# A change to a kernel

A Trainium2 kernel in raw Bass. Each change is traced through the code before it is run; then its result is given, and at the end why.

## The inputs

From the reference program:

~~~python
D_MODEL = 1024
BATCH = 1
SEQ = 256
DEPTH = 2
SC_GROUPS = 8
SC_WIDTH = 512
SC_WIDTH_CONV = 3
CF_GROUPS = 8
CF_WIDTH = 512
CF_WIDTH_CONV = 31
EV_IN = 3 * SC_WIDTH + 2 * CF_WIDTH
EV_OUT_IN = SC_WIDTH + CF_WIDTH
LRU_HEADS = 8
LRU_WIDTH = 512
LRU_BLOCK = LRU_WIDTH // LRU_HEADS
LRU_CONV = 4
LRU_C = 8.0
DIL_PATTERNS = ((128, 1), (512, 4), (2048, 16))
N_DIL_GROUPS = len(DIL_PATTERNS)
DIL_HEADS = 4
DIL_HEAD_DIM = 64
DIL_OUT = DIL_HEADS * DIL_HEAD_DIM
DIL_QKV = N_DIL_GROUPS * DIL_OUT
ATTN_BLOCK = 128
OD_IN = 2 * LRU_WIDTH + 3 * DIL_QKV
OD_OUT_IN = LRU_WIDTH + DIL_OUT
D_FF = 2816
FFN_CONV = 3
N_EVEN = (DEPTH + 1) // 2
N_ODD = DEPTH // 2
EPS = 1e-6
N_HEADS = 8
HEAD_DIM = 128
N_KV_HEADS = 2
Q_PER_KV = N_HEADS // N_KV_HEADS
ATTN_WIDTH = N_HEADS * HEAD_DIM
KV_WIDTH = N_KV_HEADS * HEAD_DIM
IDX_HEADS = 8
IDX_DIM = 64
TOPK_MAX = 256
Q_BLOCK = 128
ROPE_THETA = 500000.0
ROPE_FRACTION = 4
SSD_EXPAND = 2
SSD_INNER = SSD_EXPAND * D_MODEL
SSD_GROUPS = 4
def setup_inputs(seed=0):
    out = dict(first_inputs(seed))
    for name, value in second_inputs(seed + 1).items():
        if name != "x":
            out[name + "_2"] = value
    return out
def setup_inputs(seed=0):
    import zlib
    import numpy as np
    out = dict(_drawn_inputs(seed))
    spreads = {}
    factors = {'ev_cf_conv_b': 2.984,
     'ev_cf_ln_b': 5.711,
     'od_lru_ba': 8.0,
     'od_lru_bx': 8.0,
     'od_q_norm_g': 7.817,
     'od_k_norm_g': 8.0,
     'ffn_conv_b': 5.003,
     'norm_mix_w_2': 2.769,
     'ssd_conv_b_2': 7.348,
     'ssd_norm_w_2': 5.156,
     'norm_ffn_w_2': 3.585,
     'ffn_conv_b_2': 7.187,
     'norm_final_w_2': 8.061,
     'ssd_d_2': 4.177}
    for name, (base, spread) in spreads.items():
        noise = np.random.default_rng([zlib.crc32(name.encode()), seed]).standard_normal(out[name].shape)
        drawn = base * np.exp(spread * noise) if base else spread * noise
        out[name] = __import__('jax').numpy.asarray(drawn.astype(out[name].dtype))
    for name, factor in factors.items():
        out[name] = (out[name] * factor).astype(out[name].dtype)
    return out
~~~

## The kernel

This version passes the check below. Parts that the changes do not touch are left out, as marked.

~~~python
from contextlib import ExitStack
import numpy as np
import concourse.bass as bass
from concourse import mybir
F32 = mybir.dt.float32
F32R = mybir.dt.float32r
BF16 = mybir.dt.bfloat16
ALU = mybir.AluOpType
ACT = mybir.ActivationFunctionType
AX_X = mybir.AxisListType.X
P = 128
T = 256
D = 1024
DC = D // P
RING = 4
WSLOTS = 3
ROUND_AHEAD, SPLIT_AHEAD = 3, 2
KC = 8
HALF = KC * P
WIDE = 2 * T
# ... lines 21 to 24 left out
NC4 = SC // P
# ... lines 26 to 29 left out
DIL_G, DIL_H, DIL_D = 3, 4, 64
DIL_W = DIL_G * DIL_H * DIL_D
FF = 2816
FC = FF // P
DOWN_GROUPS = ((0, 8), (8, 8), (16, 6))
HID = 14
UP_CHUNKS = range(HID), range(HID, FC)
# ... lines 37 to 43 stand in the diff
XCH = XI // P
SH, SG, SN = 32, 4, 128
XBC = XI + 2 * SG * SN
XBC_CH = XBC // P
SSD_TAPS = 4
ROPE_THETA, ROPE_FRACTION = 500000.0, 4
IN_SPLITS = (NH * HD, NKV * HD, NKV * HD, IH * ID, ID, IH, XI, XBC, SH, D, D)
FIRST = [("ev_cf", 4), ("ev_sc", 4), ("ev_b", 2), ("ev_out", 4),
# ... lines 52 to 58 stand in the diff
    where = {}
    for name, n in stages:
        where[name] = at
        at += n
    return where, at
AT, SECOND_AT = starts(FIRST, 0)
AT2, END2 = starts(SECOND, SECOND_AT)
PER_LAYER = END2 - SECOND_AT
# ... lines 67 to 72 stand in the diff
    return [depth(stage, n) for stage, count in FIRST for n in range(count)] + 2 * layer
DEPTH_OF = depths()
def columns(parts):
    where, at = {}, 0
    for name, n in parts:
        where[name] = at
# ... lines 79 to 84 left out
    ("fw0", FFN_TAPS * FC), ("fb0", FC), ("fw1", FFN_TAPS * FC), ("fb1", FC), ("final_g", DC)])
PCOL2, P_LAYER = columns([
    ("mix_g", DC), ("ffn_g", DC), ("ssd_w", SSD_TAPS * XBC_CH), ("ssd_b", XBC_CH), ("ssd_norm", XCH),
    ("ssd_d", XCH), ("dt_bias", 1), ("a_log", 1), ("fw", FFN_TAPS * 2 * FC), ("fb", 2 * FC)])
# ... lines 89 to 95 stand in the diff
class Semaphores:
    pass
class Slab:
    def __init__(self, sems, number):
        self.sems, self.number = sems, number
        self.bank, self.use = number % RING, number // RING
        self.slot, self.turn = number % WSLOTS, number // WSLOTS
        self.depth = DEPTH_OF[number]
        self.width = self.depth * P
    def ahead(self, by):
        return Slab(self.sems, self.number + by) if self.number + by < SLABS else None
# ... lines 107 to 111 left out
    def wait_used(self, eng, half):
        if self.number >= WSLOTS:
            eng.wait_ge(self.sems.lin_done, 2 * (self.number - WSLOTS) + half + 1)
    def wait_hi(self, eng, half):
        eng.wait_ge(self.sems.w_hi, 2 * self.number + half + 1)
    def wait_split(self, eng, half):
        eng.wait_ge(self.sems.w_lo[half], self.number + 1)
    def wait_bank_free(self, eng):
        if self.number >= RING:
            eng.wait_ge(self.sems.bank_free[self.bank], self.use)
    def wait_done(self, eng):
        eng.wait_ge(self.sems.lin_done, 2 * (self.number + 1))
    def wait_released(self, eng):
        eng.wait_ge(self.sems.bank_free[self.bank], self.use + 1)
# ... lines 126 to 136 left out
def build(nc, dram):
    ctx = ExitStack()
    with ctx:
        def sb(name, shape, dtype=F32):
            return ctx.enter_context(nc.sbuf_tensor(name, shape, dtype))
        def psum(name, shape):
            return ctx.enter_context(nc.psum_tensor(name, shape, F32))
        def sem(name):
            return ctx.enter_context(nc.semaphore(name))
# ... lines 146 to 151 left out
        s.lin_done = sem("lin_done")
# ... lines 153 to 179 left out
        s.y_sc_lo = sem("y_sc_lo")
        s.u_lo = sem("u_lo")
# ... lines 182 to 199 left out
        s.ln_mean = sem("ln_mean")
        s.ln_diff = sem("ln_diff")
        s.ln_sq = sem("ln_sq")
        s.ln_var = sem("ln_var")
# ... lines 204 to 206 left out
        s.u_ready = sem("u_ready")
# ... lines 208 to 239 left out
        s.rope_in = sem("rope_in")
        s.rope_done = sem("rope_done")
        s.dt_abs = sem("dt_abs")
        s.dt_e = sem("dt_e")
# ... lines 244 to 324 left out
        def hid_parts(layer, c, n=1):
# ... lines 326 to 341 left out
        small = sb("small", [P, 64])
        sqf = sq[:, :, :].rearrange("p c t -> p (c t)")
        lin = [psum(f"lin{i}", [P, 2, T]) for i in range(RING)]
        stat = psum("stat", [P, 2 * T])
        logit = psum("logit", [P, 4, T])
# ... lines 347 to 354 left out
        first_two = logit[:, :, :].rearrange("p (n h) t -> p n h t", h=2)
        zz = cut(36, 8).rearrange("p (b c) t -> p b c t", b=4)
        prod = cut(34, 2)
        zeros = sb("zeros", [P, T])[:, :]
# ... lines 359 to 374 left out
        q2, k2, v2, qi2, ki2 = cut(0, 8), cut(8, 2), cut(10, 2), cut(12, 4), cut(57, 2)
        xbc = cut(17, XBC_CH)
# ... lines 377 to 386 left out
        dscr = sq[:, 4:8, :]
# ... lines 388 to 397 left out
        def const(name, n=P):
            return cst[:, CCOL[name]:CCOL[name] + n]
        def pcol(name, n=0):
            return par[:, PCOL[name] + n, :]
        def pcol2(l, name, n=0):
            return par[:, P_FIRST + PCOL2[name] + l * P_LAYER + n, :]
        def slab_at(stage, n, l=None):
            return Slab(s, AT[stage] + n if l is None else AT2[stage] + l * PER_LAYER + n)
        def slabs(stage, body, l=None):
# ... lines 407 to 429 left out
        def take_over(eng, stage, half, l=None):
# ... lines 431 to 433 left out
        MERGED = (8, 9, 10, 11, 12, 13, 0, 1)
# ... lines 435 to 437 left out
        def stage_released(eng, stage, l=None):
# ... lines 439 to 442 left out
        block = ctx.enter_context(nc.Block())
# ... lines 444 to 478 left out
        def _(pool):
# ... lines 480 to 509 left out
            def opening(stage, layer, l=None):
                take_over(pool, stage, 1, l)
                for n in range(COUNT[stage]):
                    split_lo(pool, slab_at(stage, n, l).ahead(SPLIT_AHEAD), 0)
                    split_lo(pool, slab_at(stage, n, l).ahead(SPLIT_AHEAD), 1)
                    if n == 0:
                        scaled_lo(MIXER_OPENING[layer], scaled_set(layer))
            def weights(stage, l=None, both=False):
                def body(slab, n, j):
                    split_lo(pool, slab.ahead(SPLIT_AHEAD), 0)
                    if both:
                        split_lo(pool, slab.ahead(SPLIT_AHEAD), 1)
                if both:
                    take_over(pool, stage, 1, l)
                slabs(stage, body, l)
            def ffn(f, n, l=None):
# ... lines 526 to 534 left out
                def up(off, count):
                    def body(slab, n, j):
                        hi, lo = ffn_parts(layer, n)
# ... lines 538 to 540 left out
                        lo_part(pool, lo, prod[:, j % 2:j % 2 + 1, :], hi).then_inc(s.hid_split, 1)
# ... lines 542 to 564 left out
            ffn(0, 2)
            opening("od_lru", 1)
            weights("od_qk", both=True)
            weights("od_v", both=True)
# ... lines 569 to 576 stand in the diff
                    later = slab.ahead(SPLIT_AHEAD)
                    later.wait_split(pool, 1)
                    split_lo(pool, later, 0)
                slabs("xbc", paired_weights, l)
                for u in range(4):
# ... lines 582 to 585 left out
                    raw = acc[:, u % 2, :, :].rearrange("p c (a b) -> p (c a) b", b=P)
                    pool.wait_ge(s.da_out, 4 * l + u + 1)
                    a_hi, a_lo = raw_set(2 + l)
                    pool.tensor_copy(a_hi[out], raw).then_inc(s.a_hi, 1)
                    pool.wait_ge(s.a_hi, 4 * l + u + 1)
                    lo_part(pool, a_lo[out], raw, a_hi[out]).then_inc(s.a_lo, 1)
# ... lines 592 to 594 left out
                def bn_add(g):
                    pool.wait_ge(s.bn_sq, SG * l + g + 1)
                    part = group_squares(g)
                    pool.tensor_tensor(part[:, 0:2, :], part[:, 0:2, :], part[:, 2:4, :], ALU.add).then_inc(s.bn_pre, 1)
# ... lines 599 to 616 left out
        def _(pe):
# ... lines 618 to 621 left out
            def h_op(layer):
                return [tuple(part[:, c, :] for part in scaled_set(layer)) for c in range(DC)]
# ... lines 624 to 627 left out
            def paired_halves(slab, n, pairs, wait_chunk):
# ... lines 629 to 637 left out
                for k in range(last + 1):
                    if wait_chunk is not None:
# ... lines 640 to 646 left out
                mm.then_inc(s.lin_done, 1)
# ... lines 648 to 652 left out
                mm.then_inc(s.lin_done, 1)
            def hid_op(layer, chunks=range(KC)):
                return [tuple(part[:, 0, :] for part in hid_parts(layer, c)) for c in chunks]
            def tile_of(slab, half, k):
                part = slice(k * P, (k + 1) * P)
                return w_hi[slab.slot][:, half, part], w_lo[slab.slot][:, half, part]
            def slab_products(slab, rhs, waits=(None, None), between=None):
                slab.wait_bank_free(pe)
                wait_chunk, wait_rest = waits
                for half in range(2):
                    if half == 1 and between is not None:
                        between()
                    slab.wait_split(pe, half)
                    out = lin[slab.bank][:, half, :]
                    w = [tile_of(slab, half, k) for k in range(len(rhs))]
                    last = len(rhs) - 1
                    if half == 0 and wait_rest is not None:
                        for k, chunk in enumerate(rhs):
                            wait_chunk(k)
                            nc.tensor.matmul(out, w[k][0], chunk[0], start=(k == 0), stop=False)
                            nc.tensor.matmul(out, w[k][1], chunk[0], start=False, stop=False)
                        for k, chunk in enumerate(rhs):
                            wait_rest(k)
                            mm = nc.tensor.matmul(out, w[k][0], chunk[1], start=False, stop=(k == last))
                    else:
                        for k, chunk in enumerate(rhs):
                            if half == 0 and wait_chunk is not None:
# ... lines 680 to 685 stand in the diff
                slab.wait_split(pe, 1)
                for t in range(2):
                    if t == 1 and between is not None:
                        between()
                    out = lin[slab.bank][:, t, :].rearrange("p (a b) -> p a b", a=2)
# ... lines 691 to 695 left out
                mm.then_inc(s.lin_done, 2)
            def wide_products(stage, n, l, tokens, first=True, last=True, wait_chunk=None, between=None):
                slab = slab_at(stage, n, l)
                for half in range(2):
# ... lines 700 to 702 left out
                    for i in range(2):
                        chunk = tokens[2 * half + i]
                        if wait_chunk is not None:
# ... lines 706 to 712 left out
                    mm.then_inc(s.lin_done, 1)
# ... lines 714 to 719 left out
            def products(stage, rhs, l=None, waits=no_waits):
                slabs(stage, lambda slab, n, j: slab_products(slab, rhs, waits if n == 0 else no_waits), l)
# ... lines 722 to 735 left out
            def late_part(slab, rhs, chunks, last, wait_chunk, halves=(0, 1), first=0):
                for half in halves:
                    for k in chunks:
                        if half == 0:
                            wait_chunk(k)
                        mm = passes(lin[slab.bank][:, half, :], tile_of(slab, half, k), rhs[k],
                                    k == first and half == 0, k == last and half == 1)
                    if last in chunks:
                        mm.then_inc(s.lin_done, 1)
# ... lines 745 to 750 left out
                def wait_hi(k):
                    pe.wait_ge(s.h_hi, DC * n + k + 1)
                def wait_lo(k):
                    half = DC // 2
                    if k < half:
                        pe.wait_ge(s.h_lo_p, half * n + k + 1)
                    else:
                        pe.wait_ge(s.h_lo_v, half * n + k - half + 1)
                return wait_hi, wait_lo
            def gained_products(slab, operand, n):
                wait_hi, wait_lo = normed(n)
                def wait_chunk(c):
                    wait_hi(c)
                    wait_lo(c)
                late_products(slab, operand, DC - 2, wait_chunk)
                norm_mean(n)
            def scaled_number(number):
                def wait_hi(k):
                    pe.wait_ge(s.n_hi, DC * number + k + 1)
                def wait_lo(k):
                    half = DC // 2
                    if k < half:
                        pe.wait_ge(s.n_lo_p, half * number + k + 1)
                    else:
                        pe.wait_ge(s.n_lo_v, half * number + k - half + 1)
                return wait_hi, wait_lo
            def scaled(layer):
                return scaled_number(MIXER_OPENING[layer])
# ... lines 779 to 832 left out
            def first_products(rhs):
                wait_hi, wait_lo = normed(0)
                for half in range(2):
# ... lines 836 to 850 left out
                    mm.then_inc(s.lin_done, 1)
# ... lines 852 to 856 left out
            for n in (2, 3):
                slab_products(slab_at("ev_cf", n), h_op(0), scaled(0) if n == 2 else no_waits)
# ... lines 859 to 866 left out
            def ln_mean():
                pe.wait_ge(s.loaded_later, 64)
                for i, c in enumerate(CF_ORDER):
                    pe.wait_ge(s.cf_out, i + 1)
                    mm = nc.tensor.matmul(stat[:, 0:T], const("mean512"), cf_acc[:, c, :], start=(i == 0), stop=(i == NC4 - 1))
                mm.then_inc(s.ln_mean, 1)
            def ln_var():
                for k in range(NC4):
                    if k % 2 == 0:
                        pe.wait_ge(s.ln_sq, k // 2 + 1)
                    mm = nc.tensor.matmul(tr[:, 0:T], const("mean512"), sq[:, k, :],
# ... lines 878 to 910 stand in the diff
            ffn(0, 1)
            gained_products(slab_at("od_lru", 0), raw_op(1), 2)
            slab_products(slab_at("od_lru", 1), raw_op(1))
            for n in (2, 3):
                slab_products(slab_at("od_lru", n), h_op(1), scaled(1) if n == 2 else no_waits)
# ... lines 916 to 939 left out
            def at_logits(u):
                head, t = u // 2, u % 2
                lo = 64 * (head % 2)
# ... lines 943 to 949 left out
            def at_transposes(u):
# ... lines 951 to 956 left out
                for b in range(DIL_G * (t + 1)):
                    where = tr[:, b * P:b * P + P] if b < 4 else stat[:, T + (b - 4) * P:T + (b - 3) * P]
                    mm = nc.tensor.transpose(where, score[:, u % 2, b * P:b * P + P], ident)
                mm.then_inc(s.at_tr, 1)
            def at_values(u):
                head, t = u // 2, u % 2
                lo, nb = 64 * (head % 2), DIL_G * (t + 1)
# ... lines 964 to 990 left out
            for u in range(1, UNITS):
                if u + 2 == 4:
                    slab_at("od_qk", 5).wait_released(pe)
                if u in BESIDE:
                    half, k = BESIDE.index(u) // 2, BESIDE.index(u) % 2 * (NC4 // 2)
                    late_part(od_out[0], out_operand, range(k, k + NC4 // 2), OUT_LAST, wait_out_chunk, (half,))
# ... lines 997 to 1001 left out
            late_part(od_out[1], out_operand, range(NC4), OUT_LAST, wait_out_chunk)
            for slab in od_out[0:2]:
                late_part(slab, out_operand, range(NC4, OUT_LAST + 1), OUT_LAST, wait_out_chunk)
            closing(od_out[2:4], out_operand, None)
# ... lines 1006 to 1012 stand in the diff
                        pe.wait_ge(s.rope_done, 8 * l + 3)
                    else:
# ... lines 1015 to 1026 stand in the diff
                    mm = nc.tensor.transpose(tr[:, t * IH:(t + 1) * IH], dscr[WI_AT:WI_AT + IH, 2, t * P:t * P + P],
                                             ident[WI_AT:WI_AT + IH, WI_AT:WI_AT + IH])
                mm.then_inc(s.wi_tr, 1)
                for n in range(4):
                    slab_products(slab_at("q", n, l), operand)
# ... lines 1032 to 1048 left out
                def xbc_slab(slab, n, j):
# ... lines 1050 to 1052 left out
                    if n == 0:
                        pe.wait_ge(s.rope_done, 8 * l + 8)
# ... lines 1055 to 1066 left out
                def running_sums(c):
                    if c >= 2:
                        pe.wait_ge(s.ssd_exp, SH * l + 2 * c - 2)
                    for i in range(2):
                        head = ident_b[:, 2 * c + i:2 * c + i + 1].to_broadcast([P, P])
# ... lines 1072 to 1188 left out
        def _(act):
            def weights_hi(slab, halves=(0, 1)):
                if slab is None:
                    return
                part = slice(0, slab.width)
                for half in halves:
                    slab.wait_landed(act, half)
                    slab.wait_used(act, half)
                    nc.scalar.activation(w_hi[slab.slot][:, half, part], w_raw[slab.slot][:, half, part], ACT.Copy)\
                        .then_inc(s.w_hi, 1)
            def done(slab):
                slab.wait_done(act)
                weights_hi(slab.ahead(ROUND_AHEAD))
# ... lines 1202 to 1208 left out
            def scaled(number, hi):
                for c in range(DC):
                    written = c if c < DC // 2 else c | 1
                    act.wait_ge(s.n_f32, DC * number + written + 1)
                    nc.scalar.activation(hi[:, c, :], normed_f32(c), ACT.Copy).then_inc(s.n_hi, 1)
# ... lines 1214 to 1287 left out
            first, rest = slice(CCOL["mean1024"], CCOL["mean1024"] + P), slice(CCOL["mean1024"] + P, NCONST)
# ... lines 1289 to 1292 left out
            act.dma_start(cst[:, first], dram["consts"][:, first]).then_inc(s.loaded, 16)
# ... lines 1294 to 1296 left out
            def gained_hi(chunks):
                for c in chunks:
                    act.wait_ge(s.x_loaded[c // 2], 16)
                    nc.scalar.activation(raw_set(0)[0][:, c, :], x[:, c, :], ACT.Identity, scale=pcol("mix_g0", c)).then_inc(s.h_hi, 1)
# ... lines 1301 to 1315 left out
            norm_root(0)
            weights_hi(Slab(s, 2))
            act.dma_start(cst[:, rest], dram["consts"][:, rest]).then_inc(s.loaded_later, 16)
# ... lines 1319 to 1333 stand in the diff
                nc.scalar.activation(cf_sig[:, n, :], out_of(slab, n, 1), ACT.Sigmoid).then_inc(s.cf_sig, 1)
            opening("ev_cf", 0, cf_gate)
            for n in (2, 3):
                done(slab_at("ev_cf", n))
# ... lines 1338 to 1342 left out
            def shifted_copies():
                slab_at("ev_cf", CF_DVE).wait_released(act)
                for j in range(2):
                    of = slice(64 * j, 64 * j + 64)
                    act.dma_start(cf_two[0:64, j, :], u_pad[of, CF_DVE, :]).then_inc(s.cf_shifted, 16)
                    act.dma_start(cf_two[64:P, j, 0:T + 29], u_pad[of, CF_DVE, 1:T + 30]).then_inc(s.cf_shifted, 16)
# ... lines 1349 to 1351 left out
            def sc_copy(n):
# ... lines 1353 to 1355 left out
                nc.scalar.activation(sc_x[:, n, :], lin[slab.bank][:, 1, :], ACT.Copy).then_inc(s.bank_free[slab.bank], 1)
# ... lines 1357 to 1363 left out
            for c in CF_ORDER:
# ... lines 1365 to 1370 left out
                nc.scalar.activation(cf_acc[:, c, :], logit[:, c, :] if c < CF_DVE else tr[:, 0:T], ACT.Identity,
                                     bias=pcol("cf_b", c)).then_inc(s.cf_out, 1)
# ... lines 1373 to 1377 left out
            act.wait_ge(s.ln_var, 1)
# ... lines 1379 to 1444 left out
            def at_exp(u):
                n = DIL_G * (u % 2 + 1) * P
                act.wait_ge(s.at_max, u + 1)
                nc.scalar.activation(score[:, u % 2, 0:n], score[:, u % 2, 0:n], ACT.Exp,
                                     bias=small[:, 16 + u:17 + u], accum_out=small[:, 24 + u:25 + u]).then_inc(s.at_exp, 1)
            def at_copy(u):
                n = DIL_G * (u % 2 + 1) * P
                act.wait_ge(s.at_tr, u + 1)
                first = min(n, 4 * P)
# ... lines 1454 to 1457 left out
            def at_result(u):
                head, t = u // 2, u % 2
                lo = 64 * (head % 2)
# ... lines 1461 to 1484 left out
            ffn(1, 4, lambda c: pcol2(0, "mix_g", c))
            act.wait_ge(s.loaded_later, 64)
            for i in range(3):
# ... lines 1488 to 1507 stand in the diff
                    done(slab_at("q", n, l))
                    rectified(n)
                slab = slab_at("v", 0, l)
                done(slab)
                nc.scalar.activation(v2[:, :, :], lin[slab.bank][:, :, :], ACT.Copy).then_inc(s.bank_free[slab.bank], 1)
                def da_exp(u):
                    n = (u // 2 + 1) * P
                    act.wait_ge(s.da_max, 4 * l + u + 1)
                    for i in range(QPK):
                        ins = nc.scalar.activation(da_score[u % 2][:, i, 0:n], da_score[u % 2][:, i, 0:n], ACT.Exp,
                                                   bias=small[:, 16 + i:17 + i], accum_out=small[:, 24 + i:25 + i])
                    ins.then_inc(s.da_exp, 1)
                def xbc_silu(n):
                    slab_at("xbc", n, l).wait_released(act)
                    nc.scalar.activation(xbc[:, 2 * n:2 * n + 2, :], acc[:, n % 2, :, :], ACT.Silu).then_inc(s.xbc_silu, 1)
                def xbc_conv(slab, n, j):
                    slab.wait_done(act)
                    if n == 1:
                        act.wait_ge(s.dt_chain, DT_LINKS * (l + 1))
                        nc.scalar.activation(cum_parts[0:SH, :], dtb[0:SH, 2, :], ACT.Copy).then_inc(s.cum_hi, 1)
                    if n == 3:
                        act.wait_ge(s.dt_tr, l + 1)
                        nc.scalar.activation(neg_cum_sb[:, :], tr[:, 2 * SH:4 * SH], ACT.Copy, scale=-1.0)
                        nc.scalar.activation(dt_tok_sb[:, :], tr[:, 0:4 * SH], ACT.Copy).then_inc(s.dt_tok, 1)
                    if n >= 2:
                        act.wait_ge(s.xbc_silu, 12 * l + n - 1)
                    for i in range(2):
                        ins = nc.scalar.activation(acc[:, j % 2, i, :], lin[slab.bank][:, i, :], ACT.Identity,
                                                   bias=pcol2(l, "ssd_b", 2 * n + i),
                                                   scale=pcol2(l, "ssd_w", 3 * XBC_CH + 2 * n + i))
# ... lines 1538 to 1546 left out
                def ssd_decay(c):
                    act.wait_ge(s.ssd_seg, XCH * l + c + 1)
                    for head in (2 * c, 2 * c + 1):
                        nc.scalar.activation(decay[:, head % 4, 0:T], logit[:, head % 4, :], ACT.Exp, bias=neg_cum[:, 0, head:head + 1])
                        nc.scalar.activation(decay[:, head % 4, T:T + P], decay[:, head % 4, T:T + P], ACT.Exp,
                                             bias=neg_cum[:, 1, head:head + 1]).then_inc(s.ssd_exp, 1)
# ... lines 1553 to 1632 left out
        def _(dve):
# ... lines 1634 to 1647 left out
            def opening(stage, layer, gain, l=None):
                normalise(2 * layer, MIXER_OPENING[layer], *scaled_set(layer), gain)
                for i in range(2):
                    slab = slab_at(stage, 0, l).ahead(i) if i else slab_at(stage, 0, l)
                    slab.wait_done(dve)
                    tt(first_two[:, i, :, :], lin[slab.bank][:, :, :], std[:, 0, 0:T].unsqueeze(1).to_broadcast([P, 2, T]),
                       ALU.mult).then_inc(s.bank_free[slab.bank], 1)
            def weights(slab, halves=(1,)):
                for half in halves:
                    split_lo(dve, slab.ahead(SPLIT_AHEAD), half)
# ... lines 1658 to 1932 left out
            stt(lru_m[:, :, :], lru_m[:, :, :], 1.0, lru_th[:, :, :], ALU.add, ALU.mult).then_inc(s.lru_m2, 1)
# ... lines 1934 to 1950 left out
            tt(lru_hs[:, :, :], lru_hs[:, :, :], lru_gate[:, :, :], ALU.mult).then_inc(s.lru_y, 1)
# ... lines 1952 to 1964 left out
            dve.wait_ge(s.att_hi, 1)
            lo_part(nc.vector, raw_set(1)[1][:, NC4:NC4 + 2, :], acc[:, 0, :, :], raw_set(1)[0][:, NC4:NC4 + 2, :]).then_inc(s.att_lo, 1)
            take_over(dve, "od_out", 1)
# ... lines 1968 to 2001 stand in the diff
                        dve.wait_ge(s.dt_e, l + 1)
                        softplus_ratio(ch, mag, (adt, cum))
                    elif n < 3:
# ... lines 2005 to 2012 left out
                def index_scores(t, half):
# ... lines 2014 to 2018 left out
                    for i in range(4):
                        head, rel = 4 * half + i, ix_rel[:, b, 2 * (i % 2) + i // 2, 0:n]
# ... lines 2021 to 2027 left out
                def top_eights(t, rounds):
                    n = (t + 1) * P
                    for r in rounds:
                        now = ix_sc[:, 0, 0:n] if r == 0 else ix_w[:, (r - 1) % 2, 0:n]
                        ix.link(nc.vector.max(small[:, 0:8], now))
                        ix.link(nc.vector.match_replace(ix_w[:, r % 2, 0:n], small[:, 0:8], now, TAKEN))
                def selection(t):
                    n = (t + 1) * P
                    last = ix_w[:, (TOPK // 8 - 1) % 2, 0:n]
# ... lines 2037 to 2050 stand in the diff
                        top_eights(0, range(0, rounds // 2))
                    else:
                        weights(slab_at("v", 0, l))
                        top_eights(0, range(rounds // 2, rounds))
# ... lines 2055 to 2057 left out
                def da_mask(u):
# ... lines 2059 to 2068 left out
                    nc.vector.tensor_reduce(small[:, 16:20], sc4, AX_X, ALU.max, negate=True).then_inc(s.da_max, 1)
# ... lines 2070 to 2206 left out
                def merged_rest(b):
                    dve.wait_ge(s.merged_hi, 4 * l + b + 1)
                    hi, lo = hid_parts(2 + l, MERGED[2 * b], 2)
                    stt(lo, merged_in[b], 0.5, hi.bitcast(F32), ALU.mult, ALU.subtract).then_inc(s.merged_lo, 1)
                def merge(i):
# ... lines 2212 to 2219 left out
                    for t in range(2):
                        wide_bank("ps", 4 + 2 * i, t, l).wait_released(dve)
                        tt(merged[:, t, part], merged[:, t, part], parts[t], ALU.add).then_inc(s.merged_tok, 1)
# ... lines 2223 to 2246 left out
def constants():
    c = np.zeros((P, NCONST), np.float32)
    dil = np.zeros((P, NDIL), np.float32)
    def put(name, a):
        c[:a.shape[0], CCOL[name]:CCOL[name] + a.shape[1]] = a
    put("ident", np.eye(P))
# ... lines 2253 to 2272 stand in the diff
        seen = [(k <= q) & (q - k <= w) & ((q - k) % d == 0) for w, d in DIL]
        dil[:, DIL_AT[t]:DIL_AT[t] + DIL_G * n] = np.concatenate([np.where(m, 0.0, NEG)[rows, :n] for m in seen], axis=1)
        put(f"causal{t}", np.where(k <= q, 0.0, NEG)[rows, :n])
    put("halves", np.tile(np.eye(P // 2), (2, 1)))
    after = (k >= q).astype(np.float32)
    put("tril", np.concatenate([after[0:P, :], after[P:, P:]], axis=1))
    return c, dil
def slab_of(w, cols):
    kc = w.shape[0] // P
    w = w.reshape(kc, P, w.shape[1])
    halves = [[np.ascontiguousarray(w[:, :, c[h * P:(h + 1) * P]].transpose(1, 0, 2)).reshape(P, -1) for h in range(2)]
              for c in cols]
    return np.stack([np.stack(h, axis=1) for h in halves])
def tile(n, at=0):
    return np.arange(at + n * P, at + n * P + P)
def pair(a, b, at=0, at_b=None):
    return np.concatenate([tile(a, at), tile(b, at if at_b is None else at_b)])
def pairs(n, at=0):
    return [pair(2 * j, 2 * j + 1, at) for j in range(n // 2)]
def rotary_rows(dim):
    half = dim // ROPE_FRACTION // 2
    rest = np.arange(2 * half, dim)
    split = dim // 2 - half
    return np.concatenate([np.arange(half), rest[:split]]), np.concatenate([np.arange(half, 2 * half), rest[split:]])
def head_rows(first, n):
    lower, upper = rotary_rows(HD)
    return [np.concatenate([first + h * HD + part for h in (2 * j, 2 * j + 1) for part in (lower, upper)])
# ... lines 2300 to 2306 stand in the diff
    out = []
    rows = w.shape[0] // halves
    for p in range(halves):
        for first in range(0, w.shape[1], WIDE):
            for k in range(0, rows, 4 * P):
                at = p * rows + k
                block = w[at:at + 4 * P, first:first + WIDE].reshape(2, 2, P, WIDE)
# ... lines 2314 to 2318 left out
        part = slab_of(w[c0 * P:(c0 + n) * P], pairs(DC))
# ... lines 2320 to 2325 left out
    taps, half = w.shape[0] + 1, P // 2
# ... lines 2327 to 2331 left out
def kernel(**inputs):
# ... lines 2333 to 2346 left out
    for f in range(2):
        both = np.concatenate([i["ffn_w_gate"][f], i["ffn_w_up"][f]], axis=1)
# ... lines 2349 to 2351 left out
    at = np.cumsum((0,) + IN_SPLITS)
    stages = {name: [] for name, _ in SECOND}
    for l in range(2):
# ... lines 2355 to 2365 stand in the diff
        stages["v"].append(slab_of(w, pairs(2, at[2])))
        stages["xbc"].append(slab_of(w, pairs(XBC_CH, at[7])))
        stages["z"].append(slab_of(w, pairs(XCH, at[6])))
        stages["gates"].append(wide_slabs(w[:, at[9]:], 1))
# ... lines 2370 to 2372 left out
        for part, name in zip(UP_CHUNKS, ("upA", "upB")):
# ... lines 2374 to 2379 left out
    first = [i["mix_norm_g"][0], i["ffn_norm_g"][0], i["mix_norm_g"][1], i["ffn_norm_g"][1], i["ev_sc_conv_w"][0],
# ... lines 2381 to 2393 left out
    for n, w in enumerate((i["od_lru_wa"][0], i["od_lru_wx"][0])):
        for head in range(8):
            lo = 64 * (head % 2)
# ... lines 2397 to 2405 left out
~~~

## The check

Each version is built for the chip and then run in the instruction-level simulator with its race detector on. The run must end, and the outputs must be finite and agree with the reference within bounds. A version can fail by a data race, a semaphore race, a deadlock, NaN or inf, wrong values, a read of memory that it has not written, or a refusal by the build. The simulator fills memory that was never written with NaN and refuses most reads of bytes that still belong to an earlier tile.

## Change 1, to the kernel above

~~~diff
--- before.py
+++ after.py
@@ -37,7 +37,7 @@
 UP_A, UP_B = HID, FC - HID
 NH, HD, NKV = 8, 128, 2
 QPK = NH // NKV
-WI_AT = 64
+WI_AT = 32
 IH, ID = 8, 64
 TOPK = min(256, T // 4)
 XI = 2048
@@ -52,7 +52,7 @@
          ("upA0", UP_A), ("dnA0", 4), ("upB0", UP_B), ("dnB0", 8),
          ("od_lru", 4), ("od_qk", 6), ("od_v", 3), ("od_out", 4),
          ("upA1", UP_A), ("dnA1", 4), ("upB1", UP_B), ("dnB1", 8)]
-SECOND = [("kidtwi", 1), ("qi", 2), ("k", 1), ("q", 4), ("v", 1), ("xbc", 12), ("z", 8),
+SECOND = [("qi", 2), ("kidtwi", 1), ("k", 1), ("q", 4), ("v", 1), ("xbc", 12), ("z", 8),
           ("gates", 8), ("pa", 4), ("ps", 8), ("out", 4),
           ("upA", UP_A), ("dnA", 4), ("upB", UP_B), ("dnB", 8)]
 def starts(stages, at):
@@ -67,6 +67,8 @@
 SLABS = SECOND_AT + 2 * PER_LAYER
 COUNT = dict(FIRST + SECOND)
 def depth(stage, n):
+    if stage == "kidtwi":
+        return KC // 2
     return 6 if stage == "od_out" or (stage[:3] == "dnB" and n >= 4) else KC
 def depths():
     layer = [depth(stage, n) for stage, count in SECOND for n in range(count)]
@@ -89,7 +91,7 @@
 NPARAM = P_FIRST + 2 * P_LAYER
 CCOL, NCONST = columns([
     ("ident", P), ("mean1024", P), ("mean512", P), ("mean64", P),
-    ("cos_attn", T), ("sin_attn", T), ("cos_idx", T), ("cos_ki", T), ("sin_idx", T), ("sin_ki", T),
+    ("cos_attn", T), ("sin_attn", T), ("cos_idx", T), ("sin_idx", T),
     ("causal0", P), ("causal1", T), ("tril", T + P), ("halves", P // 2)])
 DIL_AT = (0, DIL_G * P)
 NDIL = DIL_G * (P + T)
@@ -569,8 +571,8 @@
             residual("od_out", 3)
             ffn(1, 4)
             for l in range(2):
-                opening("kidtwi", 2 + l, l)
-                weights("qi", l, both=True)
+                opening("qi", 2 + l, l)
+                weights("kidtwi", l, both=True)
                 for stage in ("k", "q", "v"):
                     weights(stage, l)
                 def paired_weights(slab, n, j):
@@ -680,6 +682,24 @@
                                 wait_chunk(k)
                             mm = passes(out, w[k], chunk, k == 0, k == last)
                     mm.then_inc(s.lin_done, 1)
+            def one_half_products(slab, rhs, waits):
+                wait_hi, wait_lo = waits
+                out = lin[slab.bank][:, 0, :]
+                slab.wait_bank_free(pe)
+                for k in range(KC):
+                    half, at = k // slab.depth, k % slab.depth
+                    if at == 0:
+                        slab.wait_split(pe, half)
+                    w = tile_of(slab, half, at)
+                    wait_hi(k)
+                    nc.tensor.matmul(out, w[0], rhs[k][0], start=(k == 0), stop=False)
+                    nc.tensor.matmul(out, w[1], rhs[k][0], start=False, stop=False)
+                for k in range(KC):
+                    half, at = k // slab.depth, k % slab.depth
+                    wait_lo(k)
+                    mm = nc.tensor.matmul(out, tile_of(slab, half, at)[0], rhs[k][1], start=False, stop=(k == KC - 1))
+                    if at == slab.depth - 1:
+                        mm.then_inc(s.lin_done, 1)
             def slab_tokens(slab, layer, between=None):
                 slab.wait_bank_free(pe)
                 slab.wait_split(pe, 0)
@@ -878,33 +898,22 @@
                                           start=(k == 0), stop=(k == NC4 - 1))
                 mm.then_inc(s.ln_var, 1)
             for n in range(COUNT["ev_sc"]):
-                slab_products(slab_at("ev_sc", n), h_op(0))
+                slab_products(slab_at("ev_sc", n), h_op(0), between=ln_mean if n == 3 else None)
                 if n == 2:
                     cf_products()
-            ln_mean()
             for n in range(COUNT["ev_b"]):
-                slab_products(slab_at("ev_b", n), h_op(0))
-                if n == 0:
-                    ln_var()
+                slab_products(slab_at("ev_b", n), h_op(0), between=ln_var if n == 0 else None)
             def wait_mixed(k):
-                pe.wait_ge(s.y_sc_lo, 1)
-            def gated_chunks(slab, operand, halves):
-                for half in halves:
-                    out = lin[slab.bank][:, half, :]
-                    for k in range(NC4, KC):
-                        w = tile_of(slab, half, k)
-                        pe.wait_ge(s.u_ready, k - NC4 + 1)
-                        nc.tensor.matmul(out, w[0], operand[k][0], start=(k == NC4 and half == 0), stop=False)
-                        nc.tensor.matmul(out, w[1], operand[k][0], start=False, stop=False)
-                    for k in range(NC4, KC):
-                        pe.wait_ge(s.u_lo, k - NC4 + 1)
-                        nc.tensor.matmul(out, tile_of(slab, half, k)[0], operand[k][1], start=False, stop=False)
+                if k < NC4:
+                    pe.wait_ge(s.y_sc_lo, 1)
+                else:
+                    pe.wait_ge(s.u_lo, k - NC4 + 1)
             ev_out = [slab_at("ev_out", j) for j in range(4)]
             for slab in ev_out[0:2]:
                 slab.wait_bank_free(pe)
                 for half in range(2):
                     slab.wait_split(pe, half)
-                gated_chunks(slab, hid_op(0), range(2))
+                late_part(slab, hid_op(0), range(NC4, KC), NC4 - 1, wait_mixed, first=NC4)
             for slab in ev_out[0:2]:
                 late_part(slab, hid_op(0), range(NC4), NC4 - 1, wait_mixed, first=NC4)
             closing(ev_out[2:4], hid_op(0), None)
@@ -1006,7 +1015,7 @@
             ffn(1, 3)
             def layer(l):
                 operand, raw = h_op(2 + l), raw_op(2 + l)
-                gained_products(slab_at("kidtwi", 0, l), raw, 4 + 2 * l)
+                gained_products(slab_at("qi", 0, l), raw, 4 + 2 * l)
                 def index_products(b):
                     t, half = b // 2, b % 2
                     if b == 0:
@@ -1015,12 +1024,13 @@
                         pe.wait_ge(s.ix_rel, 4 * l + b)
                     for i in range(4):
                         head = 4 * half + i
+                        lo = ID * (head % 2)
                         mm = nc.tensor.matmul(logit[:, 2 * (i % 2) + i // 2, 0:(t + 1) * P],
-                                              qi2[:, head // 2, t * P:t * P + P],
-                                              ki2[:, head % 2, 0:(t + 1) * P], start=True, stop=True)
+                                              qi2[lo:lo + ID, head // 2, t * P:t * P + P],
+                                              ki2[lo:lo + ID, 0, 0:(t + 1) * P], start=True, stop=True)
                     mm.then_inc(s.ix_mm, 1)
-                slab_products(slab_at("qi", 0, l), raw)
-                slab_products(slab_at("qi", 1, l), operand, scaled(2 + l))
+                slab_products(slab_at("qi", 1, l), raw)
+                one_half_products(slab_at("kidtwi", 0, l), operand, scaled(2 + l))
                 slab_products(slab_at("k", 0, l), operand)
                 pe.wait_ge(s.rope_in, l + 1)
                 for t in range(2):
@@ -1319,15 +1329,17 @@
             act.dma_start(cst[:, 0:P], dram["consts"][:, 0:P]).then_inc(s.loaded_later, 16)
             act.dma_start(gate_w[:, :, :], dram["gate_w"]).then_inc(s.loaded_later, 16)
             act.dma_start(dil, dram["dil"]).then_inc(s.loaded_later, 16)
-            def opening(stage, layer, evict, l=None):
+            def opening(stage, layer, evict=None, l=None):
                 first, second = slab_at(stage, 0, l), slab_at(stage, 0, l).ahead(1)
                 done(first)
                 scaled(MIXER_OPENING[layer], scaled_set(layer)[0])
-                first.wait_released(act)
-                evict(first, 0)
+                if evict is not None:
+                    first.wait_released(act)
+                    evict(first, 0)
                 done(second)
-                second.wait_released(act)
-                evict(second, 1)
+                if evict is not None:
+                    second.wait_released(act)
+                    evict(second, 1)
             def out_of(slab, n, half):
                 return first_two[:, n, half, :] if n < 2 else lin[slab.bank][:, half, :]
             def cf_gate(slab, n):
@@ -1488,20 +1500,20 @@
                 rows = slice(i * SH, (i + 1) * SH)
                 nc.scalar.activation(ident_b[rows, :], ident[rows, rows], ACT.Copy)
             def layer(l):
-                def step_input(slab, n):
-                    if n == 0:
-                        nc.scalar.activation(dscr[0:WI_AT + IH, 2, :], first_two[0:WI_AT + IH, 0, 1, :], ACT.Identity,
-                                             bias=pcol2(l, "dt_bias")[0:WI_AT + IH, :]).then_inc(s.rope_in, 1)
-                opening("kidtwi", 2 + l, step_input, l)
+                opening("qi", 2 + l, None, l)
                 nc.scalar.activation(small[0:SH, 40:41], pcol2(l, "a_log")[0:SH, :], ACT.Exp).then_inc(s.a_exp, 1)
-                act.wait_ge(s.dt_abs, l + 1)
-                nc.scalar.activation(dscr[0:SH, 3, :], dscr[0:SH, 3, :], ACT.Exp, scale=-1.0).then_inc(s.dt_e, 1)
+                slab = slab_at("kidtwi", 0, l)
+                slab.wait_done(act)
+                nc.scalar.activation(dscr[0:WI_AT + IH, 2, :], lin[slab.bank][0:WI_AT + IH, 0, :], ACT.Identity,
+                                     bias=pcol2(l, "dt_bias")[0:WI_AT + IH, :]).then_inc(s.rope_in, 1)
+                weights_hi(slab.ahead(ROUND_AHEAD))
                 def rectified(b):
                     n = (b // 2 + 1) * P
                     act.wait_ge(s.ix_mm, 4 * l + b + 1)
                     nc.scalar.activation(ix_rel[:, b, :, 0:n], logit[:, :, 0:n], ACT.Relu).then_inc(s.ix_rel, 1)
-                done(slab_at("qi", 1, l))
                 done(slab_at("k", 0, l))
+                act.wait_ge(s.dt_abs, l + 1)
+                nc.scalar.activation(dscr[0:SH, 3, :], dscr[0:SH, 3, :], ACT.Exp, scale=-1.0).then_inc(s.dt_e, 1)
                 act.wait_ge(s.wi_tr, l + 1)
                 nc.scalar.activation(small[:, 42:58], tr[:, 0:2 * IH], ACT.Copy).then_inc(s.wi_copied, 1)
                 for n in range(4):
@@ -1968,34 +1980,33 @@
             add_residual("od_out", None, 3)
             ffn(1, 4)
             def layer(l):
-                opening("kidtwi", 2 + l, lambda c: pcol2(l, "mix_g", c), l)
+                opening("qi", 2 + l, lambda c: pcol2(l, "mix_g", c), l)
                 rope_unit = [0]
-                def rope(out, slab, cos, sin):
-                    r, part = rope_unit[0], stat[:, :].rearrange("p (c t) -> p c t", t=T)
-                    raw = first_two[:, r, :, :] if r < 2 else lin[slab.bank]
+                def rope(out, slab, cos, sin, block, rows=slice(0, P), copy=None):
+                    r, part = rope_unit[0], stat[:, :].rearrange("p (c t) -> p c t", t=T)[:, 0:out.shape[1], :]
+                    raw = first_two[:, r, :, :] if r < 2 else lin[slab.bank][:, 0:out.shape[1], :]
                     slab.wait_done(dve)
-                    lower, upper = slice(0, P // 2), slice(P // 2, P)
-                    tt(out, raw[:, :, :], cos, ALU.mult)
+                    tt(out[rows, :, :], raw[rows, :, :], cos[rows, :, :], ALU.mult)
                     if r:
                         dve.wait_ge(s.rope_done, 8 * l + r)
                     rope_unit[0] += 1
-                    for to, of in ((lower, upper), (upper, lower)):
-                        ins = tt(part[to, :, :], raw[of, :, :], sin[of, :, :], ALU.mult)
+                    for at in range(rows.start, rows.stop, 2 * block):
+                        lower, upper = slice(at, at + block), slice(at + block, at + 2 * block)
+                        for to, of in ((lower, upper), (upper, lower)):
+                            ins = tt(part[to, :, :], raw[of, :, :], sin[of, :, :], ALU.mult)
                     if r < 2:
                         ins.then_inc(s.rope_part, 1)
                         dve.wait_ge(s.rope_part, 2 * l + r + 1)
                     else:
                         ins.then_inc(s.bank_free[slab.bank], 1)
                         slab.wait_released(dve)
-                    tt(out, out, part, ALU.add).then_inc(s.rope_done, 1)
-                def tables(which):
-                    return [const(f"{f}_{which}", T).unsqueeze(1).to_broadcast([P, 2, T]) for f in ("cos", "sin")]
+                    if copy is not None:
+                        tt(out[copy, :, :], out[rows, :, :], part[rows, :, :], ALU.add)
+                    tt(out[rows, :, :], out[rows, :, :], part[rows, :, :], ALU.add).then_inc(s.rope_done, 1)
+                def tables(which, chunks=2):
+                    return [const(f"{f}_{which}", T).unsqueeze(1).to_broadcast([P, chunks, T]) for f in ("cos", "sin")]
                 dt, adt, cum = (dtb[0:SH, i, :] for i in range(3))
                 arg, mag = dscr[0:SH, 2, :], dscr[0:SH, 3, :]
-                dve.wait_ge(s.rope_in, l + 1)
-                stt(mag, arg, -1.0, arg, ALU.mult, ALU.max).then_inc(s.dt_abs, 1)
-                rope(ki2[:, :, :], slab_at("kidtwi", 0, l),
-                     *[const(f"{f}_idx", 2 * T).rearrange("p (c t) -> p c t", t=T) for f in ("cos", "sin")])
                 ch = Chain(dve, s.dt_chain, DT_LINKS * l)
                 def step_sizes(n):
                     if n == 0:
@@ -2037,14 +2048,17 @@
                     ix.link(ts(sel[:, t, 0:n], last, TAKEN / 2, NEG, ALU.is_gt, ALU.mult))
                     ix.link(tt(sel[:, t, 0:n], sel[:, t, 0:n], const(f"causal{t}", n), ALU.add))
                 for n in range(2):
-                    rope(qi2[:, 2 * n:2 * n + 2, :], slab_at("qi", n, l), *tables("idx"))
+                    rope(qi2[:, 2 * n:2 * n + 2, :], slab_at("qi", n, l), *tables("idx"), ID // 2)
+                dve.wait_ge(s.rope_in, l + 1)
+                stt(mag, arg, -1.0, arg, ALU.mult, ALU.max).then_inc(s.dt_abs, 1)
+                rope(ki2[:, 0:1, :], slab_at("kidtwi", 0, l), *tables("idx", 1), ID // 2, slice(ID, P), slice(0, ID))
                 take_over(dve, "k", 1, l)
                 weights(slab_at("k", 0, l))
-                rope(k2[:, :, :], slab_at("k", 0, l), *tables("attn"))
+                rope(k2[:, :, :], slab_at("k", 0, l), *tables("attn"), HD // 2)
                 rounds = TOPK // 8
                 for n in range(4):
                     weights(slab_at("q", n, l))
-                    rope(q2[:, 2 * n:2 * n + 2, :], slab_at("q", n, l), *tables("attn"))
+                    rope(q2[:, 2 * n:2 * n + 2, :], slab_at("q", n, l), *tables("attn"), HD // 2)
                     if n < 2:
                         index_scores(0, n)
                     elif n == 2:
@@ -2253,20 +2267,18 @@
     put("mean1024", np.full((P, P), 1 / 1024))
     put("mean512", np.full((P, P), 1 / 512))
     put("mean64", np.kron(np.eye(2), np.full((64, 64), 1 / 64)))
-    for name, dim, bases in (("attn", HD, (0,)), ("idx", ID, (0, 32))):
+    for name, dim, bases in (("attn", HD, (0,)), ("idx", ID, (0, ID))):
         rot = dim // ROPE_FRACTION
         half = rot // 2
         inv = np.float32(ROPE_THETA) ** (-np.arange(0, rot, 2, dtype=np.float32) / np.float32(rot))
         ang = np.arange(T, dtype=np.float32)[None, :] * inv.astype(np.float32)[:, None]
         cos, sin = np.ones((P, T), np.float32), np.zeros((P, T), np.float32)
         for at in bases:
-            cos[at:at + half] = cos[P // 2 + at:P // 2 + at + half] = np.cos(ang)
-            sin[at:at + half], sin[P // 2 + at:P // 2 + at + half] = np.sin(ang), -np.sin(ang)
+            to = at + dim // 2
+            cos[at:at + half] = cos[to:to + half] = np.cos(ang)
+            sin[at:at + half], sin[to:to + half] = np.sin(ang), -np.sin(ang)
         put(f"cos_{name}", cos)
         put(f"sin_{name}", sin)
-    second = (np.arange(P) % 64 >= 32)[:, None]
-    put("cos_ki", np.where(second, cos, 0))
-    put("sin_ki", np.where(second, sin, 0))
     q, k = np.arange(T)[:, None], np.arange(T)[None, :]
     for t in range(2):
         rows, n = slice(t * P, (t + 1) * P), (t + 1) * P
@@ -2300,7 +2312,7 @@
             for j in range(n // 2)]
 def index_rows(first, n):
     lower, upper = rotary_rows(ID)
-    chunks = [np.concatenate([first + h * ID + part for part in (lower, upper) for h in (2 * c, 2 * c + 1)])
+    chunks = [np.concatenate([first + h * ID + part for h in (2 * c, 2 * c + 1) for part in (lower, upper)])
               for c in range(n // 2)]
     return [np.concatenate(chunks[2 * j:2 * j + 2]) for j in range(n // 4)]
 def wide_slabs(w, halves):
@@ -2355,11 +2367,9 @@
         w = i["w_in_2"][l]
         lower, upper = (at[4] + part for part in rotary_rows(ID))
         dt, wi = np.arange(at[8], at[9]), np.arange(at[5], at[6])
-        unused = 256 - P - SH - IH
-        none = w.shape[1] + np.arange(unused)
-        stages["kidtwi"].append(slab_of(np.concatenate([w, np.zeros((D, unused), np.float32)], axis=1),
-                                        [np.concatenate([lower, none[0:32], upper, none[32:64],
-                                                         dt, lower, wi, none[64:], upper])]))
+        none = np.zeros((D, P - ID - SH - IH), np.float32)
+        small = np.concatenate([w[:, dt], w[:, wi], none, w[:, lower], w[:, upper]], axis=1)
+        stages["kidtwi"].append(small.reshape(1, 2, KC // 2, P, P).transpose(0, 3, 1, 2, 4).reshape(1, P, 2, HALF // 2))
         stages["qi"].append(slab_of(w, index_rows(at[3], IH)))
         stages["q"].append(slab_of(w, head_rows(at[0], NH)))
         stages["k"].append(slab_of(w, head_rows(at[1], NKV)))
~~~

### Trace

1. Hunks in order.
 - `WI_AT` goes from 64 to 32.
 - `SECOND` order becomes qi, qi, kidtwi, k.
 - `depth("kidtwi")` becomes 4, so `width` is 512.
 - `cos_ki`/`sin_ki` leave the constants.
 - Pool: `opening("qi")`, then `weights("kidtwi", both=True)`.
 - PE: new `one_half_products`. `ln_mean` and `ln_var` move between slab halves. `gated_chunks` gives way to `late_part`. Index matmuls contract 64 rows.
 - ACT: `opening` may skip eviction, the step input reads `lin`, and the `dt_abs` wait moves after `k`.
 - DVE: `rope` gains `block`, `rows` and `copy`, and the ki rope becomes the third unit.
 - Host: idx tables, `index_rows` and the kidtwi packing change.

2. Packing. The columns are dt 32, wi 8, none 128-64-32-8 = 24, lower 32, upper 32, which sum to 128. The reshape `(1, 2, 4, 128, 128)` with transpose `(0,3,1,2,4)` gives `[1, P, 2, 512]`: half h holds contraction chunks 4h..4h+3. `tile_of(slab, half, at)` with `half = k // 4`, `at = k % 4` picks chunk k. At k=0 this is (0,0), at k=5 (1,1), at k=7 (1,3). Rounding covers 0:512 through `slab.width`, and the tiles end at column 512. The loader and the final DRAM join are left out; depths of 6 already pass through them.

3. Counts in `one_half_products`. `lin_done` rises in the second loop at k=3 and k=7, two per slab, so `wait_done` at 2(n+1) holds. The k=3 increment follows every hi and lo weight read of half 0, since the first loop is wholly earlier and the Trainium skill says matmuls complete in program order. `wait_used` for half 0 therefore cannot pass early. The start flag stands at k=0 only, and only half 0 of the bank is written. Both halves' splits are awaited, at k=0 and k=4.

4. Could the split and rounding order starve? Pool's `opening("qi")` at n=0 splits kidtwi (ahead 2) before `scaled_lo`. At n=1 it splits k, and `weights("kidtwi", both=True)` splits q0. DVE takes over at k and splits half 1 of q1. ACT rounds k after qi0, q0 after qi1, q1 after kidtwi, and q2 after k. Slab q1's slot was kidtwi's, whose completion ACT has awaited. The sequence has no gap; the body of `take_over` is left out, but DVE's call at `k`, the fourth slab, remains.

5. First two slabs. PE computes qi0 and qi1 from `raw`, and DVE multiplies both by `std` into `first_two[:, 0..1]`. Rope units r=0,1 read those and r=2 reads `lin` of kidtwi, which used scaled `operand`, so no std factor is missing. ACT no longer reads `first_two`, so its dropped `wait_released` guards nothing there. Does the `a_exp` write to `small[:,40]` lose its order against the previous layer? ACT's `scaled` waits on `n_f32` from DVE's new normalise, later in DVE order than that layer's DVE readers.

6. Who releases kidtwi's bank? ACT reads `lin[bank][0:40,0,:]` and raises `rope_in`. DVE waits `rope_in >= l+1`, then ropes and increments `bank_free` once. ACT's read precedes both DVE's read of the bank and the release, so neither a collision nor early reuse follows. The `dscr` write comes after PE has consumed all normalised chunks, so the norm's use of `sq` is past.

7. The step chain. DVE writes `mag` after `rope_in`, before the k rope. ACT waits for `done(k)` and then `dt_abs`, so PE can finish k: its bank precedes q0's, and the k slab does not depend on `dt_e`. PE waits `rope_in` after k, then transposes `dscr[32:40]` with `ident[32:40,32:40]`. Start 32 is a row-tile boundary. The bias is sliced 0:40 where 0:72 was used before; it needs zeros at 32..39, within the old range.

8. Rope arithmetic. `rotary_rows(64)` gives lower = 0..7 plus 16..39, 32 rows, and upper the other 32. Per head the rows are now lower then upper, and the tables put angles at 0..7, 32..39, 64..71 and 96..103. For qi, `at` = 0 and 64 with blocks of 32. `part[lower] = raw[upper]*(-sin)` and `part[upper] = raw[lower]*sin` is the right rotation. Attention has `to = 64`, as before. For ki, rows 64:128 give one trip, 64:96 against 96:128.

9. Operands of the ki rope. `out` is `[P,1,T]`, and `part` and `raw` are cut to one chunk. The multiply has one PSUM input with SBUF sin. The adds take SBUF `out[64:128]` and PSUM `part[64:128]`: one SBUF tensor input, so the mixed-quadrant hang does not apply. At r=2 `rope_done >= 8l+2` protects stat, and `wait_released` orders the adds after the multiplies.

10. The copy add reads `out[64:128]` and writes 0:64; the next add overwrites 64:128. Is that write after read exposed? The PSUM page gives VectorE a strict FIFO and the VectorE page says the next op, if held, does not start until the pipe empties, while that page's warning concerns reads after writes. The second add reads no output of the first. Its increment comes after the copy in the same FIFO; existing multiplies into `part` likewise put their increment on the last one. This remains a modest risk with the detector, since `rope_done` waits elsewhere guard a similar reuse of stat.

11. Index products. PE awaits `rope_done` 8l+3, now qi0, qi1 and ki. Heads 0..3 have lo 0, 64, 0, 64 and logit indices 0, 2, 1, 3. `logit` is four 1 KiB pieces, so even heads fill its first bank and odd heads its second. The two row tiles never share a bank, which closes the row-tile collision. The copy supplies ki at 0:64 and the original at 64:128, matching qi's head rows. The ReLU pairing index is unchanged.

12. `late_part` replacing `gated_chunks`. For chunks 4..7 the start falls on k=4, half 0. Half 1 starts with cleared bits and overwrites. `NC4-1` is not among the chunks, so there is no early `lin_done`. Removed wait: `u_ready`. `u_lo >= k-3` stands in, the lo part being formed from the hi part; the producer lines are left out. Chunks 0..3 still await `y_sc_lo` and supply the two counts per slab.

13. `ln_mean` now precedes half 1 of ev_sc 3 and awaits four `cf_out`. A cycle would need ACT or DVE to require ev_sc 3 complete before the last `cf_out`. The PE convolution precedes it at n=2, and ACT's final `activation` needs that output. `ln_var` precedes half 1 of ev_b 0 and needs `ln_sq`. Most of ACT lines 1357-1377 and the DVE body are left out, so this order stays open; no printed line forms the cycle.

14. The printed changes agree in counts, layout and bank separation. The riskiest new access is the row-tiled index matmul, closed by `2 * (i % 2) + i // 2`. Residual risks are a deadlock around the moved layer-norm products, then a detector report on the copy add. The forecast is a pass.

Verdict before the run: it passes the check (chance of passing: 76 in 100).

### Result

The version failed with a data race.

~~~text
RaceCondition: Single-core race (core 0)
READ(logit) without proper synchronization with prior op WRITE(logit) which is DVE instruction #777, but this READ is only synchronized with DVE instructions through #776.
Prior Instruction I-19931 : DVE TensorTensor wait:S[lin_done]>=200 out=[dt.float32@logit_set:[[1024, 128], [1, 512]]] in=[dt.float32@lin3_set:[[512, 128], [1, 512]], dt.float32@std_set:[[1024, 128], [0, 2], [1, 256]]] op=AluOpType.mult  update:S[bank_free3]++1
Current Instruction I-19935 : DVE TensorTensor wait:S[lin_done]>=200 out=[dt.float32@arena_set+3072:[[18944, 128], [1, 512]]] in=[dt.float32@logit_set:[[1024, 128], [1, 512]], dt.float32@cst_set+1024:[[2368, 128], [0, 2], [1, 256]]] op=AluOpType.mult 
~~~

## Trying a fix

The prior instruction, DVE #777, is the `opening` product that writes `first_two[:, 0]` from `lin3` and increments `bank_free3`. I-19935 is the first product of rope unit 0, reading that tile. Its `lin_done` >= 200 proves only that PE finished slab 99, qi0. Before the change, ACT's `first.wait_released` preceded `rope_in`, and DVE awaited `rope_in` before unit 0; moving the ki rope behind the qi ropes removed that chain. DVE must itself await the increment, so units below 2 need `slab.wait_released`, which names the product. The copy add has a like gap: the next add overwrites `out[64:128]`, which it reads, unguarded. `rope_done` guards such reuse of `stat`, so `rope_part` should count the copy: three increments per layer.

~~~diff
--- before.py
+++ after.py
@@ -1986,5 +1986,8 @@
                     r, part = rope_unit[0], stat[:, :].rearrange("p (c t) -> p c t", t=T)[:, 0:out.shape[1], :]
                     raw = first_two[:, r, :, :] if r < 2 else lin[slab.bank][:, 0:out.shape[1], :]
-                    slab.wait_done(dve)
+                    if r < 2:
+                        slab.wait_released(dve)
+                    else:
+                        slab.wait_done(dve)
                     tt(out[rows, :, :], raw[rows, :, :], cos[rows, :, :], ALU.mult)
                     if r:
@@ -1997,10 +2000,11 @@
                     if r < 2:
                         ins.then_inc(s.rope_part, 1)
-                        dve.wait_ge(s.rope_part, 2 * l + r + 1)
+                        dve.wait_ge(s.rope_part, 3 * l + r + 1)
                     else:
                         ins.then_inc(s.bank_free[slab.bank], 1)
                         slab.wait_released(dve)
                     if copy is not None:
-                        tt(out[copy, :, :], out[rows, :, :], part[rows, :, :], ALU.add)
+                        tt(out[copy, :, :], out[rows, :, :], part[rows, :, :], ALU.add).then_inc(s.rope_part, 1)
+                        dve.wait_ge(s.rope_part, 3 * l + 3)
                     tt(out[rows, :, :], out[rows, :, :], part[rows, :, :], ALU.add).then_inc(s.rope_done, 1)
                 def tables(which, chunks=2):
~~~

Each qi bank is released once by its `opening` product, and the next release of that bank is a later DVE rope, so `use + 1` is exact. `rope_part` reaches 3l+1, 3l+2 and 3l+3 in DVE order. A left-out wait on `rope_part` would break the new count, though none is likely. The larger risk is an arena hazard that the first report hid, since `rope_in` no longer precedes the qi writes. A pass is more likely than not. Chance of passing: 74 in 100.

The patched version passed the check.

The run confirms the missing wait on the `first_two` write and the new `rope_part` counts; the patched version was not run on a chip. Waiting on `bank_free` cures the reported fault. "units below 2 need" is too wide: unit 1 was already ordered by `rope_part`. The copy add's hazard is of another kind, a write after a read, and no run shows that it needs a wait; the wait it was given, not tested alone, may only add order. That no left-out wait uses `rope_part` was a guess.

## Why change 1 failed

In the check, a VectorE read of bytes that VectorE wrote must be ordered after that write by an explicit drain or by a semaphore: by a wait on an increment raised by the write or by a later VectorE compute instruction, or through another engine that waited on such an increment. TensorE's `lin_done` comes before that write and cannot supply it. The old chain through `rope_in` did so for unit 0.

The rule comes from the message, and the Trainium skill's VectorE page agrees that a VectorE read straight after a VectorE write can be stale without a semaphore. That page also measured one intervening DVE op as enough, and the multiply for `i = 1` stands between here. Harm on a chip is therefore unclear, perhaps absent.

The trace in hindsight. Step 5 went wrong: "ACT no longer reads `first_two`, so its dropped `wait_released` guards nothing there." It treated the wait as protecting only ACT's read, and did not follow the semaphore that ACT raised after it.

The same step noted that units 0 and 1 read `first_two` but never asked which semaphore DVE waits on after its own write. The moved `dve.wait_ge(s.rope_in, l + 1)`, now below the qi ropes, showed the loss.

Step 10 asked about same-engine order for the copy add, a write after read. The report did not name that add, and the patched version put a wait after it, so these runs leave the question open. Steps 13 and 14 kept a deadlock around `ln_mean` and `ln_var` as the leading residual risk, and step 14's forecast of a pass was wrong. The patched version has those lines too and does not deadlock in the simulator.

To carry over. When a change reorders stages or drops an engine's read, follow each removed or moved wait through the semaphores it fed. In the check, a VectorE read of VectorE-written data needs an explicit drain, or a wait on an increment raised by that write or a later VectorE compute instruction, or on a semaphore that another engine raised after such a wait; the matmul's `lin_done` does not supply it.
